# A change to a kernel

A Trainium2 kernel in Tile. Each change is traced through the code before it is run; then its result is given, and at the end why.

## The inputs

From the reference program:

~~~python
D_MODEL = 1024
BATCH = 1
SEQ = 2048
DEPTH = 1
N_MEM = 256
CONV_WIDTH = D_MODEL // 2
CONV_KERNEL = 31
RET_WIDTH = D_MODEL - CONV_WIDTH
RET_HEADS = 4
RET_HEAD_DIM = RET_WIDTH // RET_HEADS
RET_CHUNK = 128
ROPE_BASE = 10000.0
IN_COLS = 2 * CONV_WIDTH + 4 * RET_WIDTH
SPLITS = (CONV_WIDTH, 2 * CONV_WIDTH, 2 * CONV_WIDTH + RET_WIDTH,
          2 * CONV_WIDTH + 2 * RET_WIDTH, 2 * CONV_WIDTH + 3 * RET_WIDTH)
XATTN_HEADS = 4
XATTN_HEAD_DIM = D_MODEL // XATTN_HEADS
D_FF = 4 * D_MODEL
LN_EPS = 1e-5
DN_ALPHA = (2.0 * DEPTH) ** 0.25
DN_BETA = (8.0 * DEPTH) ** -0.25
kernel_name = "deepnorm_conformer_retention_hybrid"
_first_inputs = setup_inputs
_narrow_inputs = setup_inputs
~~~

The reference program's inputs, by name, type and shape:

~~~text
x: float32 [1, 2048, 1024]
mem: float32 [1, 256, 1024]
w_in: float32 [1, 1024, 3072]
conv_w: float32 [1, 31, 512]
conv_b: float32 [1, 512]
conv_ln_g: float32 [1, 512]
conv_ln_b: float32 [1, 512]
ret_gn_g: float32 [1, 512]
ret_gn_b: float32 [1, 512]
w_out: float32 [1, 1024, 1024]
ln1_g: float32 [1, 1024]
ln1_b: float32 [1, 1024]
w_xq: float32 [1, 1024, 1024]
w_xk: float32 [1, 1024, 1024]
w_xv: float32 [1, 1024, 1024]
w_xo: float32 [1, 1024, 1024]
ln2_g: float32 [1, 1024]
ln2_b: float32 [1, 1024]
w_up: float32 [1, 1024, 4096]
w_down: float32 [1, 4096, 1024]
ln3_g: float32 [1, 1024]
ln3_b: float32 [1, 1024]
~~~

## The kernel

This version passes the check below. Parts that the changes do not touch are left out, as marked.

~~~python
import math
from contextlib import ExitStack
import numpy as np
import concourse.bass as bass
import concourse.tile as tile
from concourse import mybir
from concourse.masks import make_identity
from concourse._compat import with_exitstack
F32 = mybir.dt.float32
F32R = mybir.dt.float32r
AF = mybir.ActivationFunctionType
ALU = mybir.AluOpType
PSUM = bass.MemoryType.PSUM
P = 128
D = 1024
S = 2048
KT = D // P
T = 1024
NH = S // T
# ... lines 20 to 23 left out
NMEM = 256
XH = 4
DFF = 4096
FT = DFF // P
NF = FT // 2
DEEP = 4
EPS = 1e-5
ALPHA = 2.0 ** 0.25
BUFS = {"V": 3, "W": 1, "X": 16, "Ya": 10, "Yb": 6, "Z": 8, "R": 4, "B": 2, "Ha": 2, "Hb": 3, "Hc": 3}
@with_exitstack
def hybrid_layer(ctx: ExitStack, tc: tile.TileContext, a: dict, out: bass.AP):
    nc = tc.nc
    sp = nc.sync
    ordered = {"pe": False, "rest": False}
    def follow(ins, other):
        tc.add_manual_dep(ins.ins, other.ins.name,
                          mybir.DependencyInfo(mybir.DependencyClass.NoSync, mybir.DependencyReason.DATA),
                          reason="order as written")
    class Engine:
        def __init__(self, eng, kind):
            self.eng, self.kind, self.last = eng, kind, None
        def __getattr__(self, name):
            fn = getattr(self.eng, name)
            def op(*args, **kw):
                ins = fn(*args, **kw)
                if ordered[self.kind]:
                    if self.last is not None:
                        follow(ins, self.last)
                    self.last = ins
                return ins
            return op
    pe = Engine(nc.tensor, "pe")
    dve, act, pool = (Engine(e, "rest") for e in (nc.vector, nc.scalar, nc.gpsimd))
    scratch = ctx.enter_context(tc.tile_pool(name="scratch", bufs=1, space=bass.MemoryType.DRAM))
    cu_d = scratch.tile([4, P, S], F32, name="cu_d")
# ... lines 59 to 64 stand in the diff
    const = ctx.enter_context(tc.tile_pool(name="const", bufs=1))
    small = ctx.enter_context(tc.tile_pool(name="small", bufs=4))
    slots = ctx.enter_context(tc.tile_pool(name="slots", bufs=1))
    psum = ctx.enter_context(tc.tile_pool(name="psum", bufs=1, space=PSUM))
    def sb(tag, shape, name, dtype=F32):
        return slots.tile(shape, dtype, name=name, tag=tag, bufs=BUFS[tag])
    def pp(name, cols=512):
        return psum.tile([P, cols], F32, name=name, tag="p", bufs=3)
    def pt_(name):
        return psum.tile([P, 512], F32, name=name, tag="t", bufs=1)
    def psm(name, cols=512):
        return psum.tile([P, cols], F32, name=name, tag="s", bufs=2)
    def pw(name):
        return psum.tile([P, 512], F32, name=name, tag="w", bufs=2)
    last_load = [None]
    def load(dst, src):
        i = sp.dma_start(dst, src)
        if last_load[0] is not None:
            follow(i, last_load[0])
        last_load[0] = i
        return i
# ... lines 86 to 92 left out
        pe.matmul(ps, lhsT=lhsT, rhs=rhs, start=start, stop=stop, **kw)
    def transpose(dst, src):
        pe.transpose(dst, src, ident)
    def passes(ps, lhi, llo, rhi, rlo, first, last, **kw):
        matmul(ps, lhi, rhi, first, False, **kw)
        matmul(ps, lhi, rlo, False, False, **kw)
        matmul(ps, llo, rhi, False, last, **kw)
    def run(units, hooks):
        hooks = sorted(hooks, key=lambda q: q[0])
        for i, unit in enumerate(units):
            while hooks and hooks[0][0] <= i:
                hooks.pop(0)[1]()
            unit()
        for _, fn in hooks:
            fn()
# ... lines 108 to 118 left out
    def lo_dve(lo, raw, hi):
        dve.tensor_tensor(lo, raw, hi.bitcast(F32), op=ALU.subtract)
# ... lines 121 to 125 left out
    def mean_rstd(src, width, st=None):
# ... lines 127 to 138 left out
    def norm_late(z, st=None):
        mv, rs = mean_rstd(z, D, st)
        nb = small.tile([P, 1], F32, name="nb", tag="nb")
        pool.tensor_scalar(nb, mv[:, 0:1], rs, -1.0, op0=ALU.mult, op1=ALU.mult)
        return lambda: act.activation(z, z, AF.Identity, scale=rs, bias=nb)
    def affine(z, g, b, dst, cut=512):
        for eng, sl in ((dve, slice(0, cut)), (pool, slice(cut, 1024)))[:1 if cut == D else 2]:
            eng.tensor_tensor(z[:, sl], z[:, sl], g[:, sl], op=ALU.mult)
            eng.tensor_tensor(z[:, sl], z[:, sl], b[:, sl], op=ALU.add)
        return sp.dma_start(dst, z)
    def layer_norm(z, g, b, dst):
        norm(z)
        return affine(z, g, b, dst)
    def layer_norm_last(z, g, b, dst, st):
# ... lines 153 to 155 left out
        sl = slice(704, 1024)
# ... lines 157 to 186 left out
        for _ in range(n):
# ... lines 188 to 196 left out
    def queue_conv(h, c, tb, u):
        state = {}
        o = tb * 512
        def first():
# ... lines 201 to 206 left out
        def last():
            tap(TAPS - 1)
            ev = sb("Z", [P, 512], "cev")
            act.copy(ev, state["acc"])
            t0 = h * T + o
# ... lines 212 to 219 left out
    def split_next():
        raw_ahead(fed[1] + 4)
        _, split, raw = feed[fed[1]]
        fed[1] += 1
        split(raw)
    def feed_x(h, tb, k):
        def go():
            raw = sb("R", [P, 2, 512], "xraw")
            t0 = h * T + tb * 512
# ... lines 229 to 231 left out
            hi = sb("X", [P, 2, 512], "xhi", F32R)
            lo = sb("X", [P, 2, 512], "xlo", F32R)
# ... lines 234 to 237 left out
    def feed_w(i, k):
        def go():
            raw = sb("R", [P, 2, 384], "wraw")
            _, c, part = groups[i]
# ... lines 242 to 244 left out
            hi = sb("Ya" if k < 6 else "Yb", [P, 2, 384], "whi", F32R)
            lo = sb("Ya" if k < 4 else "Yb", [P, 2, 384], "wlo", F32R)
# ... lines 247 to 252 left out
            raw = sb("R", [P, D], "worw")
# ... lines 254 to 256 left out
            hi = sb("X", [P, D], "wohi", F32R)
            lo = sb("X", [P, D], "wolo", F32R)
# ... lines 259 to 263 left out
    states = sb("Z", [P, 2, HEADS, P], "states")
# ... lines 265 to 269 left out
    def head_tile(h, hd, tt, wg, sg, gn, extra):
        xt = xall[h, tt // 4]
        tk = slice((tt % 4) * P, (tt % 4 + 1) * P)
        gi = h * (T // P) + tt
        aux = sb("Hc", [P, 4, P], "aux")
        act.dma_start(aux[:, 0:2, :], a["rope"][gi])
        ps = pp("pjh", 384)
        def unit(k):
            xh, xl = xt[k // 2]
            wh, wl = wg[k // 2]
            passes(ps, xh[:, k % 2, tk], xl[:, k % 2, tk], wh[:, k % 2, :], wl[:, k % 2, :], k == 0, k == KT - 1)
        run([lambda k=k: unit(k) for k in range(KT)], stages() + extra + taps(2 if (h, hd) == (NH - 1, 3) and tt > 3 else 4 if tt else 2, 8))
        qk4 = ps[:, 0:256].rearrange("p (g s d) -> p g s d", g=2, s=2)
        rab = sb("Ha", [P, 512], "rab")
# ... lines 284 to 289 left out
        vt = aux[:, 2, :]
        act.activation(vt, ps[:, 256:384], AF.Copy, scale=vsc[:, hd:hd + 1])
        qkb = sb("Hb", [P, 512], "qkb")
        qk, qkT = qkb[:, 0:256], qkb[:, 256:512]
        dve.tensor_tensor(qk, rab[:, 0:256], rab[:, 256:512], op=ALU.add)
        new, old = states[:, gi % 2, hd, :], states[:, (gi + 1) % 2, hd, :]
# ... lines 296 to 303 left out
        def s1():
            pt = pt_("pt")
# ... lines 306 to 314 left out
        def s2():
# ... lines 316 to 319 left out
        def s3():
# ... lines 321 to 340 left out
        def s5():
# ... lines 342 to 348 left out
            t0 = h * T + tb * 512
# ... lines 350 to 352 left out
    NT = S // P
# ... lines 354 to 363 left out
    def load_b(tt):
        if tt % 2 == 0:
            t0 = tt * P
            for nm, src in (("c", cu_d), ("r", rt_d)):
                blk[nm, tt] = blk[nm, tt + 1] = sb("Ya", [P, 4, 256], nm + "blk")
                load(blk[nm, tt], src[:, :, t0:t0 + 256].rearrange("c p t -> p c t"))
        xr = sb("Z", [P, D], "xr")
        load(xr, a["x"][tt * P:(tt + 1) * P, :])
        ready[tt] = [xr]
    def prep_b(tt, bank):
        cblk = blk.pop(("c", tt))
        tk = slice((tt % 2) * P, (tt % 2 + 1) * P)
        pt = bank("bt")
# ... lines 377 to 379 left out
    def prep_b1(tt):
        xr, pt, mv, rs = ready[tt]
# ... lines 382 to 384 left out
        hhi = sb("Yb", [P, KT, P], "hhi", F32R)
        hlo = sb("Yb", [P, KT, P], "hlo", F32R)
        z = sb("Ha", [P, CW], "z")
        dve.scalar_tensor_tensor(z, pt, mv[:, 0:1], clg, op0=ALU.subtract, op1=ALU.mult)
        dve.scalar_tensor_tensor(z, z, rs, clb, op0=ALU.mult, op1=ALU.add)
        th = sb("Hb", [P, CW], "thb")
        act.activation(th, z, AF.Tanh, scale=0.5)
# ... lines 392 to 396 left out
    def prep_b2(tt):
        xr, hhi, hlo, z, _ = ready[tt]
# ... lines 399 to 401 left out
        h2 = hhi[:, 0:4, :].rearrange("p c t -> p (c t)")
        l2 = hlo[:, 0:4, :].rearrange("p c t -> p (c t)")
        act.mul(h2, pb, 0.5)
        dve.scalar_tensor_tensor(l2, pb, 0.5, h2.bitcast(F32), op0=ALU.mult, op1=ALU.subtract)
    def out_b(tt, hooks):
        xr, hhi, hlo = ready.pop(tt)[:3]
        ps = [pp("po") for _ in range(2)]
        def unit(n, i):
            sl = slice(n * 512, (n + 1) * 512)
            k = order[i]
            whi, wlo = wout[k]
            passes(ps[n], hhi[:, k, :], hlo[:, k, :], whi[:, sl], wlo[:, sl], i == 0, i == KT - 1)
            if i == KT - 1:
                dve.scalar_tensor_tensor(xr[:, sl], xr[:, sl], ALPHA, ps[n], op0=ALU.mult, op1=ALU.add)
# ... lines 416 to 419 left out
        run([lambda q=q: unit(*q) for q in seq], hooks)
# ... lines 421 to 424 left out
    def tail_hooks(tt):
        hooks = {1: [(1, load_cln)], 5: [(1, lambda: prep_b(0, pp)), (7, lambda: prep_b1(0))],
# ... lines 427 to 431 left out
            raw = sb("R", [P, 4, NMEM], "mraw")
            load(raw, a["memT"][:, k:k + 4, :])
            hi = sb("Ya", [P, 4, NMEM], "mhi", F32R)
            lo = sb("Ya", [P, 4, NMEM], "mlo", F32R)
# ... lines 436 to 439 left out
        raw = sb("R", [P, D], "craw")
        load(raw, a[w][i])
        hi = sb(tag, [P, D], "chi", F32R)
        lo = sb(tag, [P, D], "clo", F32R)
# ... lines 444 to 460 left out
    for _ in range(2 * len(KP)):
# ... lines 462 to 464 left out
    for gi, (h, c, part) in enumerate(groups):
        wg = wq.pop(gi)
        if part == 0:
            u = sb("Z", [P, TAPS - 1 + T], "u")
# ... lines 469 to 472 left out
            sg = sb("Z", [P, T], "sg")
            for tb in range(2):
                ps = [pp("pj") for _ in range(3)]
                th = sb("Z", [P, 2, 512], "th")
# ... lines 477 to 490 left out
                at = 24 if gi == 0 and tb == 0 else 16
                hooks = stages() + taps(14 if tb == 0 else 15, 24) + [(at, gate_u)]
# ... lines 493 to 501 left out
        else:
            gn = {}
            for tt in range(T // P):
                last = h == NH - 1 and c == 3
                hooks = tail_hooks(tt) if last else []
# ... lines 507 to 511 left out
    for tt in range(NT):
        hooks = stages()
        if tt + 2 < NT:
            load_b(tt + 2)
        if tt == 0:
            for k in range(4):
                split_next()
            hooks = [(n - n // 3, fn) for n, fn in hooks]
            hooks += [(n, lambda: [fn() for _, fn in stages()]) for n in (9, 12, 15)]
            l1g, l1b = [bcast("B", [n], D)[0] for n in ("ln1_g", "ln1_b")]
            hooks += [(1, lambda: prep_b(1, pp)), (4, lambda: prep_b1(1)), (5, lambda: ready[1][4]())]
        if tt + 2 < NT:
            at = 2 if tt else 11
            hooks += [(at, lambda tt=tt: prep_b(tt + 2, pt_)), (at + 3, lambda tt=tt: prep_b1(tt + 2)),
                      (at + 4, lambda tt=tt: ready[tt + 2][4]())]
        if tt + 1 < NT:
            hooks.append((9, lambda tt=tt: prep_b2(tt + 1)))
        out_b(tt, hooks)
# ... lines 530 to 532 left out
        if tt == NT - 4:
            load_mem()
            cw.append(load_c("w_xk", 0, False))
        if tt == NT - 2:
            cw.append(load_c("w_xk", 1, True, "Ya"))
            cw.append(load_c("w_xk", 2, False, "Ya"))
    ordered["pe"] = False
    kvT = {}
    for nm, w in (("k", "w_xk"), ("v", "w_xv")):
        tl = []
        for ct in range(KT):
            if nm == "k" and ct < len(cw):
                hi, lo = cw[ct]
            else:
                hi, lo = load_c(w, ct, ct % 2)
            if ct % 4 == 0:
                tl.append((sb("Z", [P, 4, NMEM], "thi", F32R), sb("Z", [P, 4, NMEM], "tlo", F32R)))
            ps = pp("pc")
            for k in range(KT):
                mh, ml = mem[k // 4]
                c = slice(k * P, (k + 1) * P)
                passes(ps[:, :NMEM], hi[:, c], lo[:, c], mh[:, k % 4, :], ml[:, k % 4, :], k == 0, k == KT - 1)
            th, tlo = tl[-1][0][:, ct % 4, :], tl[-1][1][:, ct % 4, :]
# ... lines 556 to 568 stand in the diff
                for i in range(2):
                    k = 2 * hd + i
# ... lines 571 to 595 stand in the diff
            for i in range(2):
                ta, tb_ = vh[n][i]
                hi = sb(ta, [P, 512], "ohi", F32R)
                lo = sb(tb_, [P, 512], "olo", F32R)
                act.copy(hi, raws[i][:, sl])
                (lo_dve if i else lo_pool)(lo, raws[i][:, sl], hi)
                wt.append((hi, lo))
            for mt in range(2):
                ps = pp("pc")
                for i in range(2):
                    k = 2 * hd + i
# ... lines 607 to 687 stand in the diff
        if g:
            normed.pop(tt)
        h, j = tt // 8, tt % 8 // 2
        half = [slice(0, 512), slice(512, 1024)]
# ... lines 692 to 698 stand in the diff
            keep((1, 2)[g], x0[:, half[g]])
# ... lines 700 to 706 stand in the diff
        else:
            ts = pair[2]
            act.copy(x1[:, half[1]], pt)
            keep(3, x1[:, half[1]])
            dve.tensor_tensor(ts[:, half[1]], pt, ts[:, half[0]], op=ALU.subtract)
            dve.tensor_tensor(x1[:, half[0]], pt, x1[:, half[0]], op=ALU.subtract)
            keep(6, ts[:, half[1]])
# ... lines 714 to 738 stand in the diff
        raws[h, i, k] = sb(tag, [P, 2, 512], "er")
        eload(raws[h, i, k], xo_d[h][:, i - 1, k:k + 2, :])
    def x_split(h, i, k):
        raw = raws.pop((h, i, k))
        hi = sb(XTAG[i], [P, 2, 512], "ehi", F32R)
        lo = sb(XTAG[i], [P, 2, 512], "elo", F32R)
        act.copy(hi, raw)
        late(lambda: lo_dve(lo, raw, hi))
        xo.setdefault((h, i), []).append((hi, lo))
    wraws = {}
    wup = {}
    made = [0]
    def up_load(g):
        if g < UPS:
            a0, a1 = sb("R", [P, D], "ur0"), sb("R", [P, D], "ur1")
            eload(a0, a["w_up"][2 * (g % NF)])
            eload(a1, a["w_up"][2 * (g % NF) + 1])
            wraws[g] = [a0, a1, None]
    def up_make(g, i):
        if not 0 <= g < UPS:
            return
# ... lines 760 to 766 stand in the diff
            dve.tensor_tensor(a1[:, c0], a0[:, c0], a1[:, c0], op=ALU.subtract)
        elif i == 5:
            dve.tensor_tensor(a0[:, c1], a0[:, c1], w[2][:, c1], op=ALU.subtract)
        src = {1: a0[:, c0], 2: a0[:, c1], 3: a0[:, c1], 4: a1[:, c1]}.get(i)
        if src is None:
            src = {5: w[2][:, c0], 6: w[2][:, c1], 7: a1[:, c0]}[i]
        z = sb("B" if made[0] % 10 in (6, 7) else "Z", [P, 2, 512], "uo", F32R)
        made[0] += 1
        act.copy(z[:, 0, :], src)
        late(lambda: lo_dve(z[:, 1, :], src, z[:, 0, :]))
        wup[g, i] = z
        if i == 4:
            up_load(g + 2)
    draws = {}
    def dw_load(j):
        b0, b1 = sb("Ya", [P, D], "dr0"), sb("Ya", [P, D], "dr1")
        eload(b0, a["w_down"][2 * j])
        eload(b1, a["w_down"][2 * j + 1])
        draws[j] = b0, b1, sb("W", [P, 512], "ds")
    dn = [0]
    def dw_make(j, n):
        b0, b1, t2 = draws[j]
        i = (1, 5, 2, 6, 7, 4, 3)[n]
        if i == 5:
            dve.tensor_tensor(b0[:, c0], b0[:, c1], b0[:, c0], op=ALU.subtract)
        elif i == 6:
            dve.tensor_tensor(t2, b1[:, c1], b0[:, c0], op=ALU.subtract)
        elif i == 7:
            dve.tensor_tensor(b0[:, c1], b1[:, c1], b0[:, c1], op=ALU.subtract)
        elif i == 4:
            dve.tensor_tensor(b1[:, c0], b1[:, c0], t2, op=ALU.subtract)
        src = {1: b0[:, c0], 5: b0[:, c0], 2: b1[:, c0], 6: t2, 7: b0[:, c1], 4: b1[:, c0], 3: b1[:, c1]}[i]
        z = sb(("Yb", "Yb", "V")[dn[0] % 3], [P, 2, 512], "dw", F32R)
        dn[0] += 1
        act.copy(z[:, 0, :], src)
        def low():
# ... lines 803 to 810 stand in the diff
        for k in range(4):
            hi, lo = x[k // 2]
            sl = slice(k * P, (k + 1) * P)
            passes(ps, w[:, 0, sl], w[:, 1, sl], hi[:, k % 2, :], lo[:, k % 2, :], start and k == 0, k == 3,
                   skip_group_check=True)
    def quarters(t):
# ... lines 817 to 830 stand in the diff
            def go():
                act.activation(t, t, AF.Relu)
                act.activation(t, t, AF.Square)
                sp.dma_start(dst, t)
            tail.append(go)
        def add(c, f, tb, ps, snap):
            t, dst = h_tile(c, f, tb)
            dve.tensor_tensor(t, quarters(ps), quarters(snap), op=ALU.add)
            squares(t, dst)
        for n in range(7 * UPS + 7):
            g, u = n // 7, n % 7
            before = tail[:]
            del tail[:]
            if u == 0:
                last, c = c, None
                if g < UPS:
                    c = Chain()
                    c.g, c.h, c.f = g, g // NF, g % NF
            if c:
                if u == 0:
                    c.a = pp("ua")
                    up_product(c.a, c, 1, True)
                    c.s1 = snapshot(c.a)
                elif u == 1:
                    b = pw("ub")
                    up_product(b, c, 2, True)
                    add(c, 0, 0, b, c.s1)
                elif u == 3:
                    up_product(c.a, c, 6, False)
                    c.s2 = snapshot(c.a)
                elif u == 5:
                    c.c = psm("uc")
                    up_product(c.c, c, 7, True)
                elif u == 6:
                    up_product(c.a, c, 5, False)
                    c.s3 = snapshot(c.a)
            if last:
                if u == 0:
                    add(last, 1, 1, last.c, last.s3)
                elif u == 2:
                    up_product(last.a, last, 3, False)
                    t, dst = h_tile(last, 0, 1)
# ... lines 873 to 889 left out
        for fn in tail:
# ... lines 891 to 905 left out
        raw = {}
# ... lines 907 to 913 left out
        hraw[k] = raw, [sb(t, [P, DEEP, P], "hs") for t in tags[4:]]
    def h_sum(k, n):
        raw, (s1, s2, s4) = hraw[k]
# ... lines 917 to 924 left out
    def h_split(k, i):
        raw, (s1, s2, s4) = hraw[k]
        src = {1: raw[0, 0], 2: raw[1, 0], 3: s4, 4: raw[1, 1], 5: s1, 6: s2, 7: raw[0, 1]}[i]
# ... lines 928 to 939 left out
        for tt in (2 * q, 2 * q + 1):
            z = sb("V" if (h, tt) == (1, 4) else "Z", [P, D], "acc")
            eload(z, x2_d[h * T + tt * P:h * T + (tt + 1) * P, :])
            acc[h, tt] = z
    def down_product(c, ps, i, start):
        z = hops.pop((c.k, i))
        for j in range(DEEP):
            w = wdn[c.k + j, i]
            passes(ps, z[:, 0, j, :], z[:, 1, j, :], w[:, 0, :], w[:, 1, :], start and j == 0, j == DEEP - 1,
                   skip_group_check=True)
# ... lines 950 to 959 left out
    class Norm:
        def __init__(self, z, g, b, dst):
            self.z, self.g, self.b, self.dst = z, g, b, dst
        def stats(self):
            self.mv, self.rs = mean_rstd(self.z, D)
        def finish(self):
            z = self.z
            dve.scalar_tensor_tensor(z, z, self.mv[:, 0:1], self.g, op0=ALU.subtract, op1=ALU.mult)
            dve.scalar_tensor_tensor(z, z, self.rs, self.b, op0=ALU.mult, op1=ALU.add)
            sp.dma_start(self.dst, z)
# ... lines 970 to 972 left out
    l3 = []
    def down_all():
        last = None
        carry = []
        for k in range(DOWN):
# ... lines 978 to 984 left out
            for h, tt, u in NORMS.get(k, ()):
                t0 = h * T + tt * P
# ... lines 987 to 994 left out
            def after(u, i):
# ... lines 996 to 1005 left out
                if k == 2 and u == 0:
                    l3.extend(bcast("B", [n], D)[0] for n in ("ln3_g", "ln3_b"))
                flush()
                for fn in todo[u]:
                    fn()
            c.a = pp("da")
# ... lines 1012 to 1014 left out
            b = pw("db")
# ... lines 1016 to 1018 left out
            if last:
                down_product(last, last.a, 3, False)
                add_to(last, 0, 1, last.a)
# ... lines 1022 to 1025 left out
            if last:
                down_product(last, last.c, 4, False)
                add_to(last, 1, 0, last.c)
            after(4, 4)
            c.c = psm("dc")
# ... lines 1031 to 1034 left out
            add_to(c, 1, 1, c.a)
            after(6, 5)
            last = c
        down_product(last, last.c, 4, False)
        add_to(last, 1, 0, last.c)
        t0 = T + 7 * P
        o = Norm(acc[1, 7], l3[0], l3[1], out[t0:t0 + P, :])
        o.stats()
        z = acc[1, 6]
        st = half_stats(z, None, 0)
        o.finish()
        down_product(last, last.a, 3, False)
# ... lines 1047 to 1119 stand in the diff
            put(n0 - 3, lambda j=j: dw_load(j))
            for q, o in enumerate((0, 1, 3, 4, 5, 6, 7)):
                put(n0 + o, lambda j=j, q=q: dw_make(j, q))
    b0 = 7 * (NF - 1)
    for i, n in ((1, 0), (2, 1), (6, 3), (7, 5), (5, 6), (3, 9), (4, 11)):
        for q, k in enumerate((0, 2)):
            tag = {0: "V", 1: "Ya", 2: "Yb"}[(2 * TURN.index(i) + q) // 2 % 3]
            put(b0 + max(n - 2, 0), lambda i=i, k=k, tag=tag: x_load(1, i, k, tag))
            put(b0 + n + 1 + q, lambda i=i, k=k: x_split(1, i, k))
    def first_hidden():
        h_load(0, ["R", "R", "Yb", "Yb", "B", "B", "W"])
    def sums():
        for n in range(4):
            last_sum.append(h_sum(0, n))
    e0 = 7 * (UPS - 1)
    put(e0 - 7, lambda: [w_load(f, 1) for f in range(DEEP)])
    put(e0 - 2, first_hidden)
    for n, i in ((0, 2), (1, 6), (3, 7), (5, 5)):
        put(e0 + n, lambda i=i: [w_load(f, i) for f in range(DEEP)])
    put(e0 + 2, sums)
    put(e0 + 3, lambda: h_split(0, 1))
    put(e0 + 4, lambda: h_split(0, 2), lambda: load_acc(0, 0))
    put(e0 + 5, lambda: h_split(0, 6))
    put(e0 + 6, lambda: h_split(0, 7))
# ... lines 1144 to 1150 stand in the diff
    f32 = np.float32
    half = HD // 2
    inv = np.power(f32(10000.0), -np.linspace(0.0, 1.0, half, dtype=f32)).astype(f32)
    ang = (np.arange(S, dtype=f32)[:, None] * inv[None, :]).astype(f32)
    c, s = np.cos(ang).astype(f32), np.sin(ang).astype(f32)
    rope = np.stack([np.concatenate([c, c], 1), np.concatenate([-s, s], 1)], 1)
    rope = np.ascontiguousarray(rope.reshape(S // P, P, 2, HD))
    i = np.arange(P, dtype=np.float64)
    mask = (i[None, :] >= i[:, None]).astype(f32)
    lg = np.log1p(-2.0 ** (-5.0 - np.arange(HEADS, dtype=np.float64)))
    vsc = np.exp(-lg[None, :] * (i[:, None] + 1.0)).astype(f32)
# ... lines 1162 to 1167 left out
def kernel(**inputs):
# ... lines 1169 to 1171 left out
    def tiles(w, cols):
        return w.reshape(KT, P, -1, cols).transpose(2, 1, 0, 3)
    w_in = v["w_in"][0].reshape(KT, P, 6, 4, P)
    groups = [w_in[:, :, [0, 1, 5], c] for c in range(4)] + [w_in[:, :, [2, 3, 4], c] for c in range(4)]
    lay = {
        "x": v["x"][0],
        "xT": v["x"][0].T.reshape(KT, P, S).transpose(1, 0, 2),
        "memT": v["mem"][0].T.reshape(KT, P, NMEM).transpose(1, 0, 2),
        "w_in": np.stack([g.transpose(1, 0, 2, 3).reshape(P, KT, 384) for g in groups]),
# ... lines 1181 to 1184 left out
        "w_out": v["w_out"][0].reshape(KT, P, D),
        "w_xq": v["w_xq"][0].T.reshape(KT, P, D),
        "w_xk": tiles(v["w_xk"][0], P).reshape(KT, P, D),
        "w_xv": tiles(v["w_xv"][0], P).reshape(KT, P, D),
        "w_xo": v["w_xo"][0].reshape(KT, P, D),
        "w_up": tiles(v["w_up"][0], P).reshape(FT, P, D),
        "w_down": v["w_down"][0].reshape(FT, P, D),
# ... lines 1192 to 1206 left out
~~~

## The check

Each version is built for the chip and then run in the instruction-level simulator with its race detector on. The run must end, and the outputs must be finite and agree with the reference within bounds. A version can fail by a data race, a semaphore race, a deadlock, NaN or inf, wrong values, a read of memory that it has not written, or a refusal by the build. The simulator fills memory that was never written with NaN and refuses most reads of bytes that still belong to an earlier tile. Tile gives a tile its slot at its first write; tiles of one tag take their slots in the order in which the code first writes them, while other ready work may be reordered; a deadlock over slots is found when the kernel is built. The race detector takes semaphore waits and drains, with what follows from them, as order. Queue order serves between TensorE's matmuls and transposes, except in the row-tile case below; on another engine it does not order a compute instruction's write after an earlier compute instruction's read, whatever the distance. It also counts as data races, when nothing orders them, two engines on one PSUM bank and 32-partition quadrant, reads included; two matmuls from different row tiles of one tiling mode into one bank and quadrant; and two Pool instructions in which different Q7 cores both read or both write the same 16 partitions, the cores being counted from each operand's start partition. A wait on an engine's compute instruction covers its earlier compute instructions. Most reads of SBUF or PSUM bytes last written under another tensor's name are refused, padding included.

## Change 1, to the kernel above

~~~diff
--- before.py
+++ after.py
@@ -59,6 +59,8 @@
     rt_d = scratch.tile([4, P, S], F32, name="rt_d")
     x1_d = scratch.tile([S, D], F32, name="x1_d")
     x2_d = scratch.tile([S, D], F32, name="x2_d")
+    pr_d = scratch.tile([S, D], F32, name="pr_d")
+    vo_d = [[scratch.tile([P, 2, 512], F32, name=f"vo_d{k}_{i}") for i in range(7)] for k in range(4)]
     xo_d = [scratch.tile([P, 7, 4, 512], F32, name=f"xo_d{h}") for h in range(NH)]
     h_d = [scratch.tile([P, 4, 2, 2, NF, P], F32, name=f"h_d{h}") for h in range(NH)]
     wdo_d = [[scratch.tile([P, 2, 512], F32, name=f"wdo_d{f}_{i}") for i in range(7)] for f in range(FT // 2)]
@@ -556,13 +558,16 @@
             act.copy(th, ps[:, :NMEM])
             lo_dve(tlo, ps[:, :NMEM], th)
         kvT[nm] = tl
+    XTAG = {1: "X", 2: "X", 6: "X", 7: "X", 5: "Ya", 3: "Ya", 4: "Yb"}
+    def dtag(i, n):
+        return XTAG[i] if i != 4 else ("Ya", "Yb")[n]
     qk_t = {}
+    keep = {}
+    ktag = {0: ["Ha", "Ha", "Hb", "Hb"], 1: ["Hb", "Hc", "Hc", "Hc"]}
     for hd in range(XH):
         wt = [load_c("w_xq", 2 * hd + i, i) for i in range(2)]
         n, o = hd // 2, slice((hd % 2) * NMEM, (hd % 2 + 1) * NMEM)
         for fp in range(KT // 2):
-            if hd % 2 == 0:
-                qk_t[fp, n] = (sb("X", [P, 2, 512], "qkh", F32R), sb("X", [P, 2, 512], "qkl", F32R))
             ps = pp("pc").rearrange("p (f m) -> p f m", f=2)
             for f in range(2):
                 fs = slice((2 * fp + f) * P, (2 * fp + f + 1) * P)
@@ -571,25 +576,46 @@
                     kh, kl = kvT["k"][k // 4]
                     passes(ps[:, f, :], wt[i][0][:, fs], wt[i][1][:, fs], kh[:, k % 4, :], kl[:, k % 4, :],
                            i == 0, i == 1)
-            qh, ql = qk_t[fp, n]
-            act.copy(qh[:, :, o], ps)
-            lo_dve(ql[:, :, o], ps, qh[:, :, o])
-    vo = []
-    def vo_tile(name):
-        i = 2 * len(vo) + (name == "vol")
-        return sb("Ya" if i < 10 else "Yb", [P, D], name, F32R)
+            q = fp % 2
+            def split_q(i, src):
+                if (i, q) not in qk_t:
+                    qk_t[i, q] = [sb(dtag(i, q), [P, 2, 512], nm, F32R) for nm in ("qkh", "qkl")]
+                qh, ql = qk_t[i, q]
+                act.copy(qh[:, :, o], src)
+                lo_dve(ql[:, :, o], src, qh[:, :, o])
+            if n == 0:
+                raw = keep[hd, fp] = sb(ktag[hd][fp], [P, 2, NMEM], "qkr")
+                act.copy(raw, ps)
+                split_q(1 if fp < 2 else 2, ps)
+            elif fp < 2:
+                t1 = keep[hd - 2, fp]
+                b12 = keep[hd, fp] = sb("V", [P, 2, NMEM], "qkb")
+                act.copy(b12, ps)
+                dve.tensor_tensor(t1, ps, t1, op=ALU.subtract)
+                split_q(5, t1)
+            else:
+                t1, b12, b21 = keep[hd - 2, fp - 2], keep[hd, fp - 2], keep[hd - 2, fp]
+                t2 = sb("W", [P, 2, NMEM], "qkt")
+                dve.tensor_tensor(t2, ps, t1, op=ALU.subtract)
+                dve.tensor_tensor(b12, ps, b12, op=ALU.subtract)
+                split_q(3, ps)
+                split_q(6, t2)
+                split_q(7, b12)
+                dve.tensor_tensor(b21, b21, t2, op=ALU.subtract)
+                split_q(4, b21)
+    def split_v(k, i, src):
+        z = sb("Yb", [P, 2, 512], "vw", F32R)
+        act.copy(z[:, 0, :], src)
+        lo_dve(z[:, 1, :], src, z[:, 0, :])
+        sp.dma_start(vo_d[k][i - 1], z.bitcast(F32))
     vh = [[("Ha", "Ha"), ("Hb", "Hc")], [("Hb", "Hb"), ("Hc", "Hc")]]
+    vkeep = {}
     for hd in range(XH):
         raws = []
         for i in range(2):
             raw = sb("R", [P, D], "oraw")
             load(raw, a["w_xo"][2 * hd + i])
             raws.append(raw)
-        outs = []
-        for mt in range(2):
-            t = (vo_tile("voh"), vo_tile("vol"))
-            vo.append(t)
-            outs.append(t)
         for n in range(2):
             sl = slice(n * 512, (n + 1) * 512)
             wt = []
@@ -607,81 +633,49 @@
                     th, tl = kvT["v"][k // 4]
                     ms = slice(mt * P, (mt + 1) * P)
                     passes(ps, th[:, k % 4, ms], tl[:, k % 4, ms], wt[i][0], wt[i][1], i == 0, i == 1)
-                act.copy(outs[mt][0][:, sl], ps)
-                lo_dve(outs[mt][1][:, sl], ps, outs[mt][0][:, sl])
-    stage = {}
-    probs = {}
-    def d_load(tt):
-        xr = sb("Z", [P, D], "xd")
-        load(xr, x1_d[tt * P:(tt + 1) * P, :])
-        stage[tt] = xr
-    def d_in(tt, g):
-        if g == 0:
-            hi = sb("R", [P, KT, P], "dhi", F32R)
-            lo = sb("R", [P, KT, P], "dlo", F32R)
-            stage[tt] = (stage[tt], hi, lo)
-        xr, hi, lo = stage[tt]
-        pt = (pt_ if g else psm)("dt")
-        for c in range(4):
-            o = (g * 4 + c) * P
-            transpose(pt[:, c * P:(c + 1) * P], xr[:, o:o + P])
-        hs = hi[:, g * 4:(g + 1) * 4, :].rearrange("p c t -> p (c t)")
-        act.copy(hs, pt)
-        lo_dve(lo[:, g * 4:(g + 1) * 4, :].rearrange("p c t -> p (c t)"), pt, hs)
-    def d_score(tt, n, ps, hooks):
-        xr, hi, lo = stage[tt]
-        def unit(k):
-            qh, ql = qk_t[k // 2, n]
-            passes(ps, hi[:, k, :], lo[:, k, :], qh[:, k % 2, :], ql[:, k % 2, :], k == 0, k == KT - 1)
-        run([lambda k=k: unit(k) for k in range(KT)], hooks)
-    def d_soft(tt, n, ps, pr, mx, sm):
-        h2 = slice(2 * n, 2 * n + 2)
-        dve.tensor_reduce(mx[:, h2], ps.rearrange("p (h m) -> p h m", h=2), op=ALU.max,
-                          axis=mybir.AxisListType.X)
-        dve.tensor_scalar(mx[:, h2], mx[:, h2], -1.0 / 16.0, None, op0=ALU.mult)
-        for i in range(2):
-            hd = 2 * n + i
-            ms = slice(hd * NMEM, (hd + 1) * NMEM)
-            act.activation(pr[:, ms], ps[:, i * NMEM:(i + 1) * NMEM], AF.Exp, scale=1.0 / 16.0,
-                           bias=mx[:, hd:hd + 1], accum_out=sm[:, hd:hd + 1])
-        dve.reciprocal(sm[:, h2], sm[:, h2])
-        for i in range(2):
-            hd = 2 * n + i
-            ms = slice(hd * NMEM, (hd + 1) * NMEM)
-            dve.tensor_scalar(pr[:, ms], pr[:, ms], sm[:, hd:hd + 1], None, op0=ALU.mult)
-    ph = [[("Ha", "Ha"), ("Hb", "Hb")], [("Hb", "Hc"), ("Hc", "Hc")]]
-    def d_probs(tt, g):
-        pr, parts = probs[tt]
-        pt = (psm if g else pt_)("dp")
-        for c in range(4):
-            o = (g * 4 + c) * P
-            transpose(pt[:, c * P:(c + 1) * P], pr[:, o:o + P])
-        ta, tb_ = ph[tt % 2][g]
-        hi = sb(ta, [P, 512], "phi", F32R)
-        lo = sb(tb_, [P, 512], "plo", F32R)
-        act.copy(hi, pt)
-        lo_dve(lo, pt, hi)
-        parts.append((hi, lo))
-    def d_out(tt, hooks=()):
-        xr = stage.pop(tt)[0]
-        parts = probs.pop(tt)[1]
-        ps = [pp("po") for _ in range(2)]
-        def unit(n, k):
-            sl = slice(n * 512, (n + 1) * 512)
-            hi, lo = parts[k // 4]
-            c = slice((k % 4) * P, (k % 4 + 1) * P)
-            passes(ps[n], hi[:, c], lo[:, c], vo[k][0][:, sl], vo[k][1][:, sl], k == 0, k == KT - 1)
-            if k == KT - 1:
-                dve.scalar_tensor_tensor(xr[:, sl], xr[:, sl], ALPHA, ps[n], op0=ALU.mult, op1=ALU.add)
-        run([lambda q=(n, k): unit(*q) for n in range(2) for k in range(KT)], list(hooks))
-        normed[tt] = xr
-        if tt < NT - 2:
-            return layer_norm(xr, l2g, l2b, x2_d[tt * P:(tt + 1) * P, :])
+                k = (2 * hd + mt) % 4
+                if hd < 2 and n == 0:
+                    vkeep[k] = sb("Z", [P, 2, 512], "vk")
+                    act.copy(vkeep[k][:, 0, :], ps)
+                    split_v(k, 1, ps)
+                elif hd < 2:
+                    act.copy(vkeep[k][:, 1, :], ps)
+                    dve.tensor_tensor(vkeep[k][:, 0, :], ps, vkeep[k][:, 0, :], op=ALU.subtract)
+                    split_v(k, 5, vkeep[k][:, 0, :])
+                elif n == 0:
+                    vkeep[k, 2] = sb("V", [P, 512], "vk2")
+                    act.copy(vkeep[k, 2], ps)
+                    split_v(k, 2, ps)
+                else:
+                    t2 = sb("W", [P, 512], "vt")
+                    dve.tensor_tensor(t2, ps, vkeep[k][:, 0, :], op=ALU.subtract)
+                    dve.tensor_tensor(vkeep[k][:, 1, :], ps, vkeep[k][:, 1, :], op=ALU.subtract)
+                    split_v(k, 3, ps)
+                    split_v(k, 6, t2)
+                    split_v(k, 7, vkeep[k][:, 1, :])
+                    dve.tensor_tensor(vkeep[k, 2], vkeep[k, 2], t2, op=ALU.subtract)
+                    split_v(k, 4, vkeep[k, 2])
+    TURN = [1, 2, 6, 7, 5, 3, 4]
+    UPS = NH * NF
+    c0, c1 = slice(0, 512), slice(512, 1024)
+    waiting = []
+    def late(fn):
+        flush()
+        waiting.append(fn)
+    def flush():
+        while waiting:
+            waiting.pop(0)()
+    class Chain:
+        pass
+    def snapshot(ps):
+        t = sb("Hb", [P, 512], "sn")
+        act.copy(t, ps)
+        return t
     normed = {}
     pair = {}
     def x2_turn(tt, g):
         xr = normed[tt]
-        pt = (pt_ if g else psm)("xt")
+        pt = psm("xt")
         for c in range(4):
             o = (g * 4 + c) * P
             transpose(pt[:, c * P:(c + 1) * P], xr[:, o:o + P])
@@ -692,7 +686,7 @@
         def keep(i, t):
             sp.dma_start(xo_d[h][:, i - 1, :, j * P:(j + 1) * P], t.rearrange("p (k t) -> p k t", k=4))
         if g == 0:
-            pair[tt % 2] = sb("V" if tt < NT - 2 else "Ya", [P, D], "xv")
+            pair[tt % 2] = sb("V", [P, D], "xv")
         x0 = pair[0]
         if tt % 2 == 0:
             act.copy(x0[:, half[g]], pt)
@@ -700,7 +694,7 @@
             return
         x1 = pair[1]
         if g == 0:
-            ts = pair[2] = sb("V" if tt < NT - 2 else "Yb", [P, D], "xs")
+            ts = pair[2] = sb("V", [P, D], "xs")
             act.copy(x1[:, half[0]], pt)
             dve.tensor_tensor(ts[:, half[0]], pt, x0[:, half[0]], op=ALU.subtract)
             keep(5, ts[:, half[0]])
@@ -714,25 +708,7 @@
             keep(7, x1[:, half[0]])
             pool.tensor_tensor(x0[:, half[1]], x0[:, half[1]], ts[:, half[1]], op=ALU.subtract)
             keep(4, x0[:, half[1]])
-    first_load = [True]
-    def eload(dst, src):
-        i = load(dst, src)
-        if first_load[0]:
-            follow(i, stores[NT - 4])
-            first_load[0] = False
-        return i
-    TURN = [1, 2, 6, 7, 5, 3, 4]
-    XTAG = {1: "X", 2: "X", 6: "X", 7: "X", 5: "Ya", 3: "Ya", 4: "Yb"}
-    UNIT = [1, 2, 3, 6, 4, 7, 5]
-    UPS = NH * NF
-    c0, c1 = slice(0, 512), slice(512, 1024)
-    waiting = []
-    def late(fn):
-        flush()
-        waiting.append(fn)
-    def flush():
-        while waiting:
-            waiting.pop(0)()
+    eload = load
     xo = {}
     raws = {}
     def x_load(h, i, k, tag):
@@ -760,7 +736,7 @@
         w = wraws[g]
         a0, a1 = w[:2]
         if i == 6:
-            w[2] = sb("V", [P, D], "us")
+            w[2] = sb("V" if g > 1 else "Yb", [P, D], "us")
             dve.tensor_tensor(w[2][:, c0], a1[:, c0], a1[:, c1], op=ALU.add)
             dve.tensor_tensor(w[2][:, c1], w[2][:, c0], a0[:, c0], op=ALU.subtract)
         elif i == 7:
@@ -803,8 +779,6 @@
             lo_dve(z[:, 1, :], src, z[:, 0, :])
             sp.dma_start(wdo_d[j][i - 1], z.bitcast(F32))
         late(low)
-    class Chain:
-        pass
     def up_product(ps, c, i, start):
         w = wup.pop((c.g, i))
         x = xo[c.h, i]
@@ -817,14 +791,10 @@
         return t.rearrange("p (q t) -> p q t", q=4)
     def h_tile(c, f, tb):
         return sb("Hc" if f == tb else "Ha", [P, 4, P], "hs"), h_d[c.h][:, :, f, tb, c.f, :]
-    def snapshot(ps):
-        t = sb("Hb", [P, 512], "sn")
-        act.copy(t, ps)
-        return t
     def up_all(at, ahead):
         order = [1, 2, 3, 4, 6, 7, 5]
         stream = [(m // 7 - (order[m % 7] in (3, 4)), order[m % 7]) for m in range(7 * UPS + 7)]
-        nextop = [5]
+        nextop = [2]
         tail = []
         last = c = None
         def squares(t, dst):
@@ -1047,73 +1017,253 @@
         add_to(last, 0, 1, last.a)
         t0 = T + 6 * P
         layer_norm_last(z, l3[0], l3[1], out[t0:t0 + P, :], half_stats(z, st, 1))
-    for tt in range(3):
-        d_load(tt)
-    for tt in range(2):
-        for g in range(2):
-            d_in(tt, g)
+    PAIRS = NT // 2
+    GROUPS = 2 * PAIRS
+    rows = {}
+    hop = {}
+    lsum = {}
+    vop = {}
+    def row_load(G):
+        for r in range(2):
+            z = sb("Z", [P, D], "xd")
+            t0 = (2 * (G % PAIRS) + r) * P
+            load(z, (x1_d if G < PAIRS else pr_d)[t0:t0 + P, :])
+            for g in range(2):
+                rows[G, r, g] = z[:, g * 512:(g + 1) * 512]
+    def half_load(G, r, g):
+        z = rows[G, r, g] = sb("Hb", [P, 512], "ph")
+        t0 = (2 * (G % PAIRS) + r) * P
+        load(z, pr_d[t0:t0 + P, g * 512:(g + 1) * 512])
+    def v_load(i):
+        vop[i] = []
+        for k in range(4):
+            z = sb(dtag(i, k // 2), [P, 2, 512], "vw", F32R)
+            load(z.bitcast(F32), vo_d[k][i - 1])
+            vop[i].append((z[:, 0, :], z[:, 1, :]))
+    def make(G, i, src=None):
+        tag = "R" if i in (1, 2, 6, 7) else "Yb" if i != 4 or G % 2 else "V" if G < PAIRS else "Z"
+        z = hop[G, i] = sb(tag, [P, 2, 512], "dm", F32R)
+        if src is None:
+            src = lsum[G, i]
+        act.copy(z[:, 0, :], src)
+        late(lambda: lo_dve(z[:, 1, :], src, z[:, 0, :]))
+    def piece(G, n):
+        r, g = ((0, 0), (1, 0), (1, 1), (0, 1))[n]
+        src = rows.pop((G, r, g))
+        pt = (pw if n % 2 else pt_)("dt")
+        for c in range(4):
+            transpose(pt[:, c * P:(c + 1) * P], src[:, c * P:(c + 1) * P])
+        if n == 0:
+            r11 = lsum[G, 0] = sb("Ha", [P, 512], "l11")
+            act.copy(r11, pt)
+            make(G, 1, pt)
+        elif n == 1:
+            lsum[G, 7] = sb("Hc", [P, 512], "l7")
+            dve.tensor_tensor(lsum[G, 7], lsum[G, 0], pt, op=ALU.subtract)
+            lsum[G, 8] = sb("Ha", [P, 512], "l21")
+            act.copy(lsum[G, 8], pt)
+        elif n == 2:
+            lsum[G, 5] = sb("Hc", [P, 512], "l5")
+            dve.tensor_tensor(lsum[G, 5], lsum[G, 8], pt, op=ALU.add)
+            make(G, 4, pt)
+            lsum[G, 6] = sb("Hc", [P, 512], "l6")
+            dve.tensor_tensor(lsum[G, 6], lsum[G, 5], lsum[G, 0], op=ALU.subtract)
+        else:
+            lsum[G, 3] = sb("W", [P, 512], "l3")
+            dve.tensor_tensor(lsum[G, 3], pt, lsum[G, 6], op=ALU.subtract)
+            make(G, 2, pt)
+    def d_product(ps, c, i, start):
+        z = hop.pop((c.G, i))
+        for k in range(4):
+            sl = slice(k * P, (k + 1) * P)
+            if c.G < PAIRS:
+                h, l = (t[:, k % 2, :] for t in qk_t[i, k // 2])
+            else:
+                h, l = vop[i][k]
+            passes(ps, z[:, 0, sl], z[:, 1, sl], h, l, start and k == 0, k == 3, skip_group_check=True)
+    class Norm2:
+        def __init__(self, tt):
+            self.tt = tt
+        def stats(self):
+            self.late = norm_late(normed[self.tt])
+        def finish(self):
+            self.late()
+            affine(normed[self.tt], l2g, l2b, x2_d[self.tt * P:(self.tt + 1) * P, :], 256)
+    xr = {}
+    def xr_load(G):
+        for r in range(2):
+            tt = 2 * (G % PAIRS) + r
+            z = sb("Z", [P, D], "xr")
+            load(z, x1_d[tt * P:(tt + 1) * P, :])
+            xr[tt] = z
+    def residual(c, r, n, ps, first):
+        tt = 2 * (c.G % PAIRS) + r
+        z = xr[tt][:, n * 512:(n + 1) * 512]
+        if first:
+            dve.scalar_tensor_tensor(z, z, ALPHA, ps, op0=ALU.mult, op1=ALU.add)
+        else:
+            dve.tensor_tensor(z, z, ps, op=ALU.add)
+        normed[tt] = xr[tt]
+    def soft(c, r, n, src, n0, put):
+        pr = c.pr[r]
+        mx = small.tile([P, 2], F32, name="mx", tag="mx")
+        sm = small.tile([P, 2], F32, name="sm", tag="sm")
+        dve.tensor_reduce(mx, src.rearrange("p (h m) -> p h m", h=2), op=ALU.max, axis=mybir.AxisListType.X)
+        dve.tensor_scalar(mx, mx, -1.0 / 16.0, None, op0=ALU.mult)
+        ms = [slice((2 * n + i) * NMEM, (2 * n + i + 1) * NMEM) for i in range(2)]
+        def exps():
+            for i in range(2):
+                act.activation(pr[:, ms[i]], src[:, i * NMEM:(i + 1) * NMEM], AF.Exp, scale=1.0 / 16.0,
+                               bias=mx[:, i:i + 1], accum_out=sm[:, i:i + 1])
+        def scale():
+            dve.reciprocal(sm, sm)
+            for i in range(2):
+                dve.tensor_scalar(pr[:, ms[i]], pr[:, ms[i]], sm[:, i:i + 1], None, op0=ALU.mult)
+            c.left[r] -= 1
+            if not c.left[r]:
+                t0 = (2 * c.G + r) * P
+                sp.dma_start(pr_d[t0:t0 + P, :], pr)
+        put(n0 + 1, exps)
+        put(n0 + 2, scale)
+    def d_all(at):
+        def put(n, fn):
+            at.setdefault(n, []).append(fn)
+        last = c = None
+        for n in range(7 * GROUPS + 5):
+            G, u = n // 7, n % 7
+            first = at.pop(n, [])
+            if u == 0:
+                last, c = c, None
+                if G < GROUPS:
+                    c = Chain()
+                    c.G = G
+                    c.pr, c.left = [None, None], [2, 2]
+            one = c and G < PAIRS
+            if c:
+                if u == 0:
+                    c.a = pp("da")
+                    d_product(c.a, c, 1, True)
+                    if one:
+                        c.s1 = snapshot(c.a)
+                    else:
+                        residual(c, 0, 0, c.a, True)
+                elif u == 1:
+                    b = pw("db")
+                    d_product(b, c, 2, True)
+                    if one:
+                        c.pr[0] = sb("Z", [P, D], "pr")
+                        dve.tensor_tensor(c.pr[0][:, :512], b, c.s1, op=ALU.add)
+                        soft(c, 0, 0, c.pr[0][:, :512], n, put)
+                    else:
+                        residual(c, 0, 0, b, False)
+                elif u == 3:
+                    d_product(c.a, c, 6, False)
+                    if one:
+                        c.s2 = snapshot(c.a)
+                    else:
+                        residual(c, 1, 0, c.a, True)
+                elif u == 5:
+                    c.c = psm("dc")
+                    d_product(c.c, c, 7, True)
+                    if not one:
+                        residual(c, 1, 1, c.c, True)
+                elif u == 6:
+                    d_product(c.a, c, 5, False)
+                    if one:
+                        c.s3 = snapshot(c.a)
+                    else:
+                        residual(c, 1, 1, c.a, False)
+            if last:
+                old = last.G < PAIRS
+                if u == 0 and old:
+                    last.pr[1] = sb("Z", [P, D], "pr")
+                    dve.tensor_tensor(last.pr[1][:, 512:], last.c, last.s3, op=ALU.add)
+                    soft(last, 1, 1, last.pr[1][:, 512:], n, put)
+                elif u == 2:
+                    d_product(last.a, last, 3, False)
+                    if old:
+                        soft(last, 0, 1, last.a, n, put)
+                    else:
+                        residual(last, 0, 1, last.a, True)
+                elif u == 4:
+                    d_product(last.c, last, 4, False)
+                    if old:
+                        dve.tensor_tensor(last.pr[1][:, :512], last.c, last.s2, op=ALU.add)
+                        soft(last, 1, 0, last.pr[1][:, :512], n, put)
+                    else:
+                        residual(last, 1, 0, last.c, False)
+            for fn in first:
+                fn()
+            for fn in at.pop(n, []):
+                fn()
+        for n in sorted(at):
+            for fn in at[n]:
+                fn()
+    row_load(0)
+    for n in range(4):
+        piece(0, n)
+    for i in (6, 7, 5, 3):
+        make(0, i)
+    flush()
+    row_load(1)
     l2g, l2b = [bcast("B", [n], D)[0] for n in ("ln2_g", "ln2_b")]
-    stores = {}
-    ordered["pe"] = True
-    def norm2(tt):
-        return Norm(normed[tt], l2g, l2b, x2_d[tt * P:(tt + 1) * P, :])
-    ETAG = ["R", "R", "Z", "Z"]
-    for tt in range(NT + 1):
-        ph0 = [(3, lambda: d_probs(tt - 1, 0)), (5, lambda: d_probs(tt - 1, 1))] if tt else []
-        out_hooks = []
-        if tt < NT:
-            pr = sb("Z", [P, D], "pr")
-            sm = small.tile([P, XH], F32, name="sm", tag="sm")
-            mx = small.tile([P, XH], F32, name="mx", tag="mx")
-            ps = pw("psc")
-            d_score(tt, 0, ps, ph0)
-            d_soft(tt, 0, ps, pr, mx, sm)
-            ps = pw("psc")
-            hooks = []
-            if tt + 3 < NT:
-                d_load(tt + 3)
-            if tt + 2 < NT:
-                hooks = [(3, lambda: d_in(tt + 2, 0)), (5, lambda: d_in(tt + 2, 1))]
-            d_score(tt, 1, ps, hooks)
-            if tt == NT - 1:
-                ordered["rest"] = True
-            d_soft(tt, 1, ps, pr, mx, sm)
-            probs[tt] = (pr, [])
-            if tt == NT - 1:
-                up_load(0)
-                parts = [(i, k) for i in TURN for k in (0, 2)]
-                for n in range(4):
-                    x_load(0, *parts[n], ETAG[n])
-                def part(n, more=None):
-                    x_split(0, *parts[n])
-                    if more:
-                        x_load(0, *parts[n + 4], more)
-                out_hooks = [(2, lambda: part(0, "R")), (5, lambda: part(1, "R")), (8, lambda: part(2, "Z")),
-                             (10, lambda: part(3, "Z")), (11, lambda: d_probs(tt, 0)),
-                             (13, lambda: d_probs(tt, 1)), (14, lambda: part(4, "V"))]
-        if 2 <= tt < NT:
-            out_hooks += [(4, lambda: x2_turn(tt - 2, 0)), (7, lambda: x2_turn(tt - 2, 1))]
-        if tt == NT:
-            n14 = norm2(NT - 2)
-            out_hooks = [(1, n14.stats), (2, lambda: part(5, "V")), (4, n14.finish), (6, lambda: up_make(0, 1)),
-                         (8, lambda: part(6, "Z")), (9, lambda: up_make(0, 2)), (11, lambda: part(7)),
-                         (13, lambda: up_make(0, 6))]
-        if tt >= 1:
-            stores[tt - 1] = d_out(tt - 1, out_hooks)
-    flush()
-    n15 = norm2(NT - 1)
+    ordered["pe"] = ordered["rest"] = True
     at = {}
     def put(n, *fns):
         at.setdefault(n, []).extend(fns)
-    put(0, n15.stats, lambda: x2_turn(NT - 2, 0), lambda: part(8))
-    put(1, n15.finish, lambda: x2_turn(NT - 2, 1), lambda: part(9))
-    put(2, lambda: x_load(0, *parts[11], "V"), lambda: part(10))
-    put(3, lambda: up_load(1), lambda: x_load(0, *parts[12], "V"))
-    put(4, lambda: part(11), lambda: x_load(0, *parts[13], "Z"))
-    put(5, lambda: part(12))
-    put(6, lambda: part(13))
-    put(7, lambda: x2_turn(NT - 1, 0))
-    put(8, lambda: x2_turn(NT - 1, 1))
+    for G in range(GROUPS - 1):
+        n0, X = 7 * G, G + 1
+        for n in range(4):
+            put(n0 + n, lambda X=X, n=n: piece(X, n))
+        for n, i in ((4, 6), (5, 7), (6, 5), (7, 3)):
+            put(n0 + n, lambda X=X, i=i: make(X, i))
+        if X + 1 <= PAIRS:
+            put(n0 + 4, lambda X=X: row_load(X + 1))
+        elif X + 1 < GROUPS:
+            for n, q in enumerate(((0, 0), (1, 0), (1, 1))):
+                put(n0 + 4 + n, lambda X=X, q=q: half_load(X + 1, *q))
+            put(n0 + 8, lambda X=X: half_load(X + 1, 0, 1))
+        if X >= PAIRS:
+            put(n0 + 4, lambda X=X: xr_load(X))
+    for n, i in ((0, 1), (1, 2), (3, 6), (5, 7), (6, 5), (9, 3), (11, 4)):
+        put(7 * (PAIRS - 1) + n, lambda i=i: v_load(i))
+    for G in range(PAIRS, GROUPS - 1):
+        n0, tt = 7 * G, 2 * (G - PAIRS)
+        o = [Norm2(tt), Norm2(tt + 1)]
+        put(n0 + 9, o[0].stats)
+        put(n0 + 10, o[0].finish)
+        put(n0 + 11, o[1].stats)
+        put(n0 + 12, o[1].finish)
+        if G < GROUPS - 2:
+            for n, q in enumerate(((0, 0), (0, 1), (1, 0), (1, 1))):
+                put(n0 + 14 + n, lambda tt=tt, q=q: x2_turn(tt + q[0], q[1]))
+    parts = [(i, k) for i in TURN for k in (0, 2)]
+    def part(n):
+        return lambda: x_split(0, *parts[n])
+    def part_load(n, tag):
+        return lambda: x_load(0, *parts[n], tag)
+    n0 = 7 * (GROUPS - 1)
+    put(n0, part_load(0, "Z"), part_load(1, "R"))
+    put(n0 + 3, part(0), part(1), lambda: up_load(0), part_load(2, "Z"))
+    put(n0 + 4, part_load(3, "Z"), part_load(4, "Z"))
+    put(n0 + 5, part(2), part_load(5, "Z"))
+    put(n0 + 6, part(3), part(4), lambda: x2_turn(NT - 4, 0), part_load(6, "R"))
+    put(n0 + 9, part(5), lambda: x2_turn(NT - 4, 1), lambda: up_make(0, 1), part_load(7, "R"), part_load(8, "Z"))
+    n14, n15 = Norm2(NT - 2), Norm2(NT - 1)
+    put(n0 + 10, n14.stats)
+    put(n0 + 11, lambda: up_make(0, 2), lambda: x2_turn(NT - 3, 0), part(6), lambda: x2_turn(NT - 3, 1), n14.finish)
+    d_all(at)
+    flush()
+    at = {}
+    put(0, n15.stats, part(7), part_load(9, "Z"))
+    put(1, n15.finish, part(8))
+    put(2, lambda: x2_turn(NT - 2, 0), part_load(10, "Z"))
+    put(3, lambda: x2_turn(NT - 2, 1), lambda: up_load(1), part(9))
+    put(4, lambda: x2_turn(NT - 1, 0), part_load(11, "Z"))
+    put(5, lambda: x2_turn(NT - 1, 1), part(10))
+    put(6, part(11), part_load(12, "Z"), part_load(13, "Z"))
+    put(8, part(12))
+    put(9, part(13))
     for start, end, jobs in ((14, 105, range(8)), (119, 203, range(8, 16))):
         for m, j in enumerate(jobs):
             n0 = start + (end - start) * m // 8
@@ -1144,7 +1294,7 @@
     put(e0 + 7, lambda: h_split(0, 5))
     put(e0 + 9, lambda: h_split(0, 3))
     put(e0 + 11, lambda: h_split(0, 4))
-    up_all(at, lambda n: 4 if n < 7 else 6 if n < 14 else 8)
+    up_all(at, lambda n: 3 if n < 3 else 4 if n < 7 else 6 if n < 14 else 8)
     h_load(1, ["Hb", "Hb", "Hb", "Ha", "Hc", "Hc", "Hc"])
     down_all()
 def _constants():
~~~

### Trace

**Step 1. Hunks in order.**
- Scratch: adds DRAM tiles `pr_d` [S, D] and `vo_d` (4 x 7 of [P, 2, 512]).
- Q/K hunks: `XTAG`, `dtag`, `keep` and `ktag` appear. `qk_t` is now keyed by (product i, q), in tags X/Ya/Yb. Raw blocks sit in Ha/Hb/Hc, b12 in V, t2 in W.
- V hunks: `vo` in SBUF becomes `split_v` through Yb into `vo_d`, with `vkeep` in Z and V and `vt` in W.
- The old `d_*` functions go. `TURN`, `UPS`, `late`, `flush`, `Chain` and `snapshot` move up.
- `x2_turn`: PSUM is only tag "s", and pair tiles are only V. `eload = load`.
- `up_make`: `w[2]` is in Yb for g <= 1. `nextop` becomes 2.
- Main: `row_load`, `half_load`, `v_load`, `make`, `piece`, `d_product`, `Norm2`, `residual`, `soft`, `d_all` and new schedules. `ordered["pe"]` and `ordered["rest"]` are both set before `d_all`.
- `up_all`: the look-ahead starts at 3.

**Step 2. Is the seven-product algebra right?**
From `piece`: l7 = A11-A21, l5 = A21+A22, l6 = l5-A11, l3 = A12-l6. On the B side: T1 = B12-B11, T2 = B22-T1, T3 = B22-B12, and item 4 is B21-T2.
- C11 = P1+P2 (`b` + `c.s1`).
- `c.a` after 6, 5 and 3 is P1+P6+P5+P3 = C12.
- C22 = `last.c` (P7) + `s3` (P1+P6+P5).
- C21 = P7+P4' + `s2`, and item 4 already carries the minus sign.

The `residual` calls give the same four sums. The values are right.

**Step 3. Do the operand slots fit?**
`qk_t` takes X 4x4 = 16, Ya 4+4+2 = 10 and Yb 2, against 16/10/6. The raws take Ha 2, Hb 3 and Hc 3, exactly the buffers. In the V part, kvT["v"] (4 Z) plus `vkeep` (4 Z) make 8. `vkeep[k, 2]` holds two V at a time. The default tag of `load_c` is in left-out lines, so nothing is claimed about it.

**Step 4. Does the swap to `v_load` wait on something later?**
The swap of item 1 is put at 49, and `first` runs after the product of n = 49, which is the last reader of `qk_t[1, *]`. Item 2 falls at 50, 6 at 52, 7 at 54, 5 at 55, 3 at 58 and 4 at 60. Each comes right after its own product in code order, so each slot is released by earlier code.

**Step 5. Yb for `make`.**
Two are held by item 4 of the weights, leaving four. Item 5 of X lives 7X-1 to 7X+6, item 3 lives 7X to 7X+9, and item 4 (odd X) lives 7X-5 to 7X+11. For even X at 7X+2 the live ones are 5(X), 3(X), 4(X-1) and 4(X+1): four. At 7X+7 they are 5(X+1), 3(X), 3(X+1) and one item 4: four. It fits with nothing to spare.

**Step 6. PSUM tags in `piece`.**
`pt = (pw if n % 2 else pt_)("dt")`: pieces 0 and 2 use tag "t", which has `bufs=1`. Pieces 1 and 3 use tag "w", with two. So piece 2's transposes need every reader of piece 0's tile to be finished. Those readers are `act.copy(r11, pt)`, the `act.copy(z[:, 0, :], src)` of `make(G, 1, pt)`, and the deferred `lo_dve(z[:, 1, :], src, z[:, 0, :])`.

**Step 7. When is that deferred `lo_dve` traced?**
`late(fn)` first flushes, then appends. In piece 0 it flushes the older closure and leaves lo(1) in `waiting`. Piece 1 calls no `make`: it has one `dve.tensor_tensor` into `lsum[G, 7]` and one `act.copy`. Does another job flush in between? For G = 0, the hooks at n = 0, 1 and 2 are pieces 0, 1 and 2 of X = 1. Products 1 and 2, `snapshot` and `soft` call neither `late` nor `flush`. The `exps` put at 2 also has no flush. The closure is still waiting when `piece(1, 2)` begins.

**Step 8. Piece 2 by hand, X = 1, n = 2.**
Code order:
1. four transposes into the new "t" tile;
2. `dve.tensor_tensor(lsum[G, 5], lsum[G, 8], pt, op=ALU.add)`, which reads that tile;
3. `make(G, 4, pt)`: `act.copy`, then `late`, whose flush finally traces lo(1), reading piece 0's tile.

A late trace alone would be harmless if lo(1) could be scheduled earlier: its data has been ready since piece 0.

**Step 9. Can it be scheduled earlier?**
`lo_dve` goes through the wrapper `dve`. With `ordered["rest"]` true, each op gets `follow(ins, self.last)`. Here `self.last` is the l5 add, so lo(1) must follow it. The circle is:
- lo(1) comes after the l5 add (the order edge);
- the l5 add waits for piece 2's transposes (data);
- the transposes wait for the only "t" slot;
- that slot is released only after lo(1), a reader of piece 0's tile.

No other "t" buffer exists: 3 + 1 + 2 + 2 = 8 banks are all assigned. The circle does not depend on timing.

**Step 10. Does the prologue have it too?**
`for n in range(4): piece(0, n)` runs before `ordered["pe"] = ordered["rest"] = True`. `ordered["rest"]` is False from the start in the printed code, so no edge is added and lo(1) can go ahead of the l5 add. Group 0's pieces pass. X = 1 is the first blocked.

**Step 11. Pieces 1 and 3, and 2 and the next 0.**
The "w" tile of piece 1 has direct readers only. Piece 2's lo(4) is flushed by piece 3's `make(G, 2, pt)`, and piece 3's by `make(X, 6)` at n0+4. Only the pair 0 and 2 closes a circle.

**Step 12. Remaining places.**
- - `residual`, `soft` and the `piece` sums have at most one PSUM input each, which is the limit the Trainium skill's PSUM page sets for VectorE.
- `pr_d` rows are stored by `scale` once both halves are done. Group 7's last half is scaled at n = 62. `half_load` for group 15 starts at 95.
- `n14.stats` at 115 follows the residual of 114, and `n15.stats` follows that of 116.
- `nextop` = 2 matches the pre-made operands 1 and 2.
- V for `x2_turn`: three tiles per pair, first used at n = 70, after the last V hop is consumed at 53.

**Step 13. Weighing.**
The arithmetic, the larger slot budgets and the operand swap hold. One fault is certain on every schedule: at X = 1 the single "t" bank is needed by piece 2 before the deferred low-half subtraction that frees it, and the forced VectorE order puts that subtraction behind piece 2's own add. The build's slot scheduling should find no instruction able to proceed, before any simulation. The forecast is a deadlock.

Verdict before the run: it deadlocks (chance of passing: 4 in 100).

### Result

The version deadlocked.

~~~text
DeadlockException: Deadlock detected!
Tile dt_9170 (needed by I-9171, InstMatmult from kernel.py::48) is waiting for a slot of tag 't' of pool 'psum' (bufs=1); all of that tag's slots are held by dt_9133.
If the tiles on a line above must be live at the same time, raise bufs= for their tag or give some of them another tag.
  line 1353, in kernel: with tile.TileContext(nc) as tc:
~~~

## Trying a fix

Steps 6 to 9 found it. The message's tag 't' (`bufs=1`) fits piece 2's transposes as I-9171, waiting for dt_9170, while piece 0's dt_9133 keeps the slot. A repair can trace the waiting `lo_dve` before those transposes; `flush()` at the head of `piece` does so.

~~~diff
--- before.py
+++ after.py
@@ -1050,4 +1050,5 @@
     def piece(G, n):
         r, g = ((0, 0), (1, 0), (1, 1), (0, 1))[n]
+        flush()
         src = rows.pop((G, r, g))
         pt = (pw if n % 2 else pt_)("dt")
~~~

The low half that reads piece 0's bank now precedes the l5 add in VectorE's forced order, so the slot is released by earlier code; piece 3 likewise traces the low half of piece 2 first. No tile or bank is added. The risk is a second fault hidden so far: R and Yb are filled exactly, Hb is tight where half loads meet snapshots near n = 55, and Z is tight at the handover to `up_all`, whose look-ahead is partly unprinted. Chance of passing: 62 in 100.

The patched version passed the check.

The pass confirms that the cycle is gone and that the tight counts in R, Yb, Hb and Z hold in the check; the patched version was not run on a chip. The patch cures the fault for the check. "before those transposes" is stricter than needed: tracing ahead of the l5 add would do. The flush runs in all four pieces, though piece 2's cycle alone needs it, and gives up some deferral.

## Why change 1 failed

With `ordered["rest"]` True, `follow(ins, self.last)` fixes VectorE's order as traced, and the message shows that a slot must be free before its next tile is written. A deferred VectorE reader of the old tile must therefore be traced before any VectorE instruction that needs the new one. Before the change, `d_in` and `d_probs` called `lo_dve` directly, with no `late`, and in the printed code `ordered["rest"]` was set only at `tt == NT - 1`.

On a chip. The build stops while the instructions are being ordered, so no program exists and nothing reaches a chip.

The trace in hindsight. The forecast was right, and by the true cause: steps 6 to 9 decided it, and step 10 rightly excused the prologue. Step 3 left the `load_c` tags open because those lines are not printed, and step 12's remark on `nextop` rests on a loop that is partly left out. The result confirms the tag and `bufs=1`; that the two `dt` tiles are pieces 0 and 2 of X = 1 is likely, since the message gives no group. The patched version, which adds only a flush, closes the doubts on slots (steps 3 and 5), the operand swap (step 4) and the algebra (step 2) as far as the check goes.

To carry over. When reads of a pool tile are deferred in closures and an engine is forced to follow traced order, check that each deferred reader is traced before any same-engine instruction that depends on the next tile of that slot.
